# A change to a kernel

A Trainium2 kernel in Tile. Each change is traced through the code before it is run; then its result is given, and at the end why.

## The inputs

From the reference program:

~~~python
D_MODEL = 1024
BATCH = 1
SEQ = 512
DEPTH = 1
N_MEM = 256
BLOCK = 128
FOX_HEADS = 8
FOX_HD = 64
SWA_HEADS = 8
SWA_KV_HEADS = 2
SWA_HD = 64
WINDOW = 128
MEM_HEADS = 4
MEM_HD = 128
N_BRANCH = 3
PEER_HEADS = 8
N_KEYS = 128
N_EXPERTS = N_KEYS * N_KEYS
PEER_QD = 256
PEER_TOPK = 16
PEER_CHUNK = 128
EPS = 1e-6
NEG_INF = -1e30
FOX_W = FOX_HEADS * FOX_HD
SWA_W = SWA_HEADS * SWA_HD
SWA_KV_W = SWA_KV_HEADS * SWA_HD
MEM_W = MEM_HEADS * MEM_HD
IN_WIDTHS = (FOX_W, FOX_W, FOX_W, FOX_HEADS, SWA_W, SWA_KV_W, SWA_KV_W, MEM_W, N_BRANCH * D_MODEL)
IN_COLS = 3 * FOX_W + FOX_HEADS + SWA_W + 2 * SWA_KV_W + MEM_W + N_BRANCH * D_MODEL
kernel_name = 'hybrid_fox_swa_mem_peer_block'
_drawn_inputs = setup_inputs
def setup_inputs(seed: int = 0) -> dict:
    key = jax.random.key(seed)
    ks = jax.random.split(key, 25)
    L = DEPTH
    D = D_MODEL
    def nrm(k, shape, scale):
        return scale * jax.random.normal(k, shape, jnp.float32)
    return {
        'x': nrm(ks[0], (BATCH, SEQ, D), 1.0),
        'mem': nrm(ks[1], (BATCH, N_MEM, D), 1.0),
        'norm1_g': 1.0 + nrm(ks[2], (L, D), 0.02),
        'w_in': nrm(ks[3], (L, D, IN_COLS), D ** -0.5),
        'b_gate': nrm(ks[4], (L, N_BRANCH * D), 0.02),
        'b_forget': 2.0 + nrm(ks[5], (L, FOX_HEADS), 0.5),
        'fox_q_g': 1.0 + nrm(ks[6], (L, FOX_HD), 0.02),
        'fox_k_g': 1.0 + nrm(ks[7], (L, FOX_HD), 0.02),
        'swa_q_g': 1.0 + nrm(ks[8], (L, SWA_HD), 0.02),
        'swa_k_g': 1.0 + nrm(ks[9], (L, SWA_HD), 0.02),
        'swa_sinks': nrm(ks[10], (L, SWA_HEADS), 0.5),
        'mem_norm_g': 1.0 + nrm(ks[11], (L, D), 0.02),
        'w_mem_kv': nrm(ks[12], (L, D, 2 * MEM_W), D ** -0.5),
        'mem_q_g': 1.0 + nrm(ks[13], (L, MEM_HD), 0.02),
        'mem_k_g': 1.0 + nrm(ks[14], (L, MEM_HD), 0.02),
        'w_fox_o': nrm(ks[15], (L, FOX_W, D), FOX_W ** -0.5),
        'w_swa_o': nrm(ks[16], (L, SWA_W, D), SWA_W ** -0.5),
        'w_mem_o': nrm(ks[17], (L, MEM_W, D), MEM_W ** -0.5),
        'w_out': nrm(ks[18], (L, D, D), D ** -0.5),
        'norm2_g': 1.0 + nrm(ks[19], (L, D), 0.02),
        'w_peer_q': nrm(ks[20], (L, D, PEER_HEADS * PEER_QD), D ** -0.5),
        'peer_keys1': nrm(ks[21], (L, PEER_HEADS, N_KEYS, PEER_QD // 2), (PEER_QD // 2) ** -0.5),
        'peer_keys2': nrm(ks[22], (L, PEER_HEADS, N_KEYS, PEER_QD // 2), (PEER_QD // 2) ** -0.5),
        'peer_u': nrm(ks[23], (L, N_EXPERTS, D), D ** -0.5),
        'peer_v': nrm(ks[24], (L, N_EXPERTS, D), (PEER_HEADS * PEER_TOPK) ** -0.5),
    }
def setup_inputs(seed=0):
    import zlib
    import numpy as np
    out = dict(_drawn_inputs(seed))
    spreads = {}
    factors = {'norm1_g': 6.286,
     'b_gate': 8.0,
     'fox_q_g': 8.0,
     'fox_k_g': 8.0,
     'swa_q_g': 8.0,
     'swa_k_g': 8.0,
     'swa_sinks': 105.589,
     'mem_norm_g': 8.0,
     'mem_q_g': 8.0,
     'mem_k_g': 8.0,
     'norm2_g': 47.834}
    for name, (base, spread) in spreads.items():
        noise = np.random.default_rng([zlib.crc32(name.encode()), seed]).standard_normal(out[name].shape)
        drawn = base * np.exp(spread * noise) if base else spread * noise
        out[name] = jnp.asarray(drawn.astype(out[name].dtype))
    for name, factor in factors.items():
        out[name] = (out[name] * factor).astype(out[name].dtype)
    return out
~~~

## The kernel

This version passes the check below. Parts that the changes do not touch are left out, as marked.

~~~python
from contextlib import ExitStack
import concourse.bass as bass
import concourse.tile as tile
from concourse import mybir
from concourse._compat import with_exitstack
F32 = mybir.dt.float32
F32R = mybir.dt.float32r
BF16 = mybir.dt.bfloat16
I32 = mybir.dt.int32
U32 = mybir.dt.uint32
AF = mybir.ActivationFunctionType
OP = mybir.AluOpType
AX = mybir.AxisListType
S, D, NB, KC = 512, 1024, 4, 8
NMEM = 256
EPS = 1e-6
TOPK = 16
PH = 8
NK = 128
NJ = PH * TOPK
NC = 64
GROUPS = ((0,), (1, 2, 3))
BIG = 3
DENSE = (2, 3)
ND = len(DENSE)
TD = 128 * ND
FIRST_U, COVER, DURING, AFTER = 8, 24, 25, 0
PRE_U = 13
KEPT = FIRST_U + COVER
SPILT = (128 - KEPT) // 3
AMONG, UNWEIGHED = 1.0, 14
LAG = FIRST_U + COVER + DURING + AFTER
GA_LATE = 6
URING, URING_V = 6, 3
VFAR = 3
PLAIN_ROWS, V_EARLY = 12, 5
GQ_PARTS = 2
RAW_MORE = 5
STEPS_U = 4
SPARE, STEPS_N = 4, 0.95
AHD = 3
GSPLIT = 4
GT = 4
TG = 32
GK = 4
WSLOT = 4 * 264
AHEAD, ROWS_IN, MORE = 4, 5, 2
UNREAD = 36
LATER = 400
PACE = {"search": 20.0, "choose": 8.0, "rows": 3.5}
EARLY_ROWS, PER_ROW = 183, 4.6
@with_exitstack
def tile_block(ctx: ExitStack, tc: tile.TileContext, t: dict, out: bass.AP):
    nc = tc.nc
    V, A, PE, G = nc.vector, nc.scalar, nc.tensor, nc.gpsimd
    consts = ctx.enter_context(tc.tile_pool(name="consts", bufs=1))
    big = ctx.enter_context(tc.tile_pool(name="big", bufs=1))
    small = ctx.enter_context(tc.tile_pool(name="small", bufs=4))
    psum = ctx.enter_context(tc.tile_pool(name="psum", bufs=2, space=bass.MemoryType.PSUM))
    dram = ctx.enter_context(tc.tile_pool(name="dram", bufs=1, space=bass.MemoryType.DRAM))
    wp = ctx.enter_context(tc.tile_pool(name="wp", bufs=3))
    ep = ctx.enter_context(tc.tile_pool(name="ep", bufs=1, side="right"))
    BANKS = {"mm": 2, "tp": 2, "sc": 2, "tg": 1, "acc": 1}
    mixing, two = ExitStack(), []
    mixed = mixing.enter_context(tc.tile_pool(name="mixed", bufs=1, space=bass.MemoryType.PSUM))
    def bank(tag):
        return (mixed if BANKS[tag] == 1 else psum).tile([128, 512], F32, tag=tag, name=tag, bufs=BANKS[tag])
    side, credit, inside, pace = [iter(())], [0.0], [False], ["search"]
    def pump(part=1.0):
        if inside[0]:
            return
        inside[0] = True
        credit[0] += part * PACE[pace[0]]
        while credit[0] > 0:
            if pace[0] == "search":
                cost = next(side[0], None)
            else:
                with tc.high_priority(-LATER):
                    cost = next(side[0], None)
            if cost is None:
                credit[0] = 0.0
                break
            credit[0] -= cost
        inside[0] = False
    due, share = [0.0], [0.0]
    early, loads = [], [2]
    def load_raw(src, n):
        loads[0] += 1
        pool = early[0] if early and loads[0] % (RAW_MORE + 3) >= 3 else wp
        raw = pool.tile([128, WSLOT], F32, tag="raw", name="raw")
        fill(raw, src, n)
        return raw
    def fill(raw, src, n):
        if len(src.shape) == 3:
            nc.sync.dma_start(raw[:, :n].rearrange("p (c w) -> p c w", c=src.shape[0]), src.rearrange("c p w -> p c w"))
        else:
            nc.sync.dma_start(raw[:, :n], src)
    def load(src, n, w, fetch=None, cast=None):
        pump()
        raw = (fetch or load_raw)(src, n * w)
        hi = wp.tile([128, WSLOT], F32R, tag="whi", name="whi")
        (cast or A.copy)(hi[:, :n * w], raw[:, :n * w])
        return raw[:, :n * w], hi[:, :n * w], n, src.shape[0] if len(src.shape) == 3 else 1
    def rest(loaded, pool):
        raw, hi, n, c = loaded
        w = raw.shape[1]
        lo = wp.tile([128, WSLOT], F32R, tag="wlo", name="wlo")[:, :w]
# ... lines 108 to 115 left out
        return [x.rearrange("p (n w) -> p n w", n=n) for x in (hi, lo)]
    def load_split(src, n, w, pool=None, fetch=None, cast=None):
        return rest(load(src, n, w, fetch, cast), share[0] if pool is None else pool)
    def split(hi, lo, src):
        A.copy(hi, src)
        V.tensor_sub(lo, src, hi.bitcast(F32))
    def mm3(ps, l, r, first=True, last=True):
        (lh, ll), (rh, rl) = l, r
        PE.matmul(ps, lh, rh, start=first, stop=False)
        PE.matmul(ps, lh, rl, start=False, stop=False)
        PE.matmul(ps, ll, rh, start=False, stop=last)
    def small_f(n, tag, bufs=None):
        return small.tile([128, n], F32, tag=tag, name=tag, **({"bufs": bufs} if bufs else {}))
    def wide(tag, nb, dt=F32):
        slot = big.tile([128, (1 if tag == "mg0" else BIG) * D], dt, tag=tag, name=tag)
        return slot[:, :nb * D]
    def by_token(x):
        return x.rearrange("p (b d) -> p b d", d=D)
    def by_k(x):
        return x.rearrange("p (k s) -> p k s", k=KC)
    def chunks(x):
        return [x[:, k] for k in range(x.shape[1])]
    def pair(nb):
        return [by_k(wide(tag, nb, F32R)) for tag in ("hhi", "hlo")]
    xg = by_token(wide("mg0", 1))
    cst = consts.tile([128, 5, 128], F32, name="cst")
# ... lines 142 to 145 left out
    pp = pre.enter_context(tc.tile_pool(name="pp", bufs=2))
    distb = pp.tile([128, 256], BF16, name="distb", bufs=1)
    V.memset(distb, 0.0)
    unread = bank("mm")
    for _ in range(UNREAD):
        PE.matmul(unread[:, :256], distb[:, :128], distb, start=True, stop=True)
    ident, tri, caus, iota, ones = (cst[:, i] for i in range(5))
    gcol = consts.tile([128, 46], F32, name="gcol")
    tc.keep_in_program_order(nc.scalar.dma_start(gcol, t["g_cols"]))
    first_w = []
    for half in range(2):
        first_w.append(wp.tile([128, WSLOT], F32, tag="raw", name="raw"))
# ... lines 158 to 160 left out
    eps = consts.tile([128, 24], F32, name="eps")
    V.memset(eps, EPS)
    mhalf = consts.tile([128, 24], F32, name="mhalf")
    V.memset(mhalf, -0.5)
    def rsqrt_mean(ss, n, size):
        v = small.tile([128, 24], F32, tag="rsv", name="rsv")[:, :n]
        y = small.tile([128, 24], F32, tag="rsy", name="rsy")[:, :n]
        V.scalar_tensor_tensor(v, ss, 1.0 / size, eps[:, :n], op0=OP.mult, op1=OP.add)
        G.tensor_tensor(y, v, mhalf[:, :n], op=OP.pow)
        return y
    def squares(x, dst):
        junk = big.tile([128, D], BF16, tag="junk", name="junk")
        A.activation(junk[:, :x.shape[1]], x, AF.Square, accum_out=dst)
    def new_sums(parts):
        return small.tile([128, BIG, 4], F32, tag="sums", name="sums", bufs=2)[:, :, :parts]
    def factors(sums, nb):
        ss = small_f(BIG, "rss", 2)[:, :nb]
        V.reduce_sum(ss, sums[:, :nb], axis=AX.X)
        return rsqrt_mean(ss, nb, D)
    def diagonals(r, nb):
        dg = small.tile([128, BIG, 128], F32, tag="dg", name="dg", bufs=1)
        for b in range(nb):
            A.activation(dg[:, b], ident, AF.Copy, scale=r[:, b:b + 1])
        return dg
    def turn(xs, g, hi, lo, dg=None, tags=("tp", "sc")):
        w = 128 * len(xs)
        for dc in range(KC):
# ... lines 188 to 195 left out
            if lo:
                V.scalar_tensor_tensor(lo[dc], ps[:, :w], g[:, dc:dc + 1], hi[dc].bitcast(F32),
                                       op0=OP.mult, op1=OP.subtract)
    def norm_t(xs, sums, g, hi, lo, tags=("tp", "sc")):
        turn(xs, g, hi, lo, diagonals(factors(sums, len(xs)), len(xs)), tags)
    xsum = new_sums(2)
# ... lines 202 to 204 left out
    hT = [chunks(by_k(x)) for x in (ep.tile([128, D], F32R, tag="own", name="own"),
                                    pp.tile([128, D], F32R, name="ownlo", bufs=1))]
    norm_t([xg[:, 0]], xsum, g1, *hT, tags=("tp", "sc", "tp", "sc", "tg", "acc", "mm", "tp"))
    identb = consts.tile([128, 128], BF16, name="identb")
    V.tensor_copy(identb, ident)
    hb = consts.tile([128, 24], F32, name="hb")
    nc.sync.dma_start(hb, t["b_gate_cols"])
    hbh = consts.tile([128, 24], F32, name="hbh")
# ... lines 213 to 216 left out
    grow = consts.tile([128, 16], F32, name="grow")
    rows = t["g_rows"]
    nc.sync.dma_start(grow, bass.AP(tensor=rows.tensor, offset=rows.offset, ap=[[0, 128], [1, 16]]))
    b_forget, sinks = grow[:, 0:8], grow[:, 8:16]
    causb = consts.tile([128, 128], BF16, name="causb")
    V.tensor_copy(causb, caus)
    nsink = consts.tile([128, 8], F32, name="nsink")
    V.tensor_scalar(nsink, sinks, -1.0, None, op0=OP.mult)
    slope = pp.tile([128, 8, 128], BF16, name="slope", bufs=1)
    def biases():
        raw = pp.tile([128, 256], F32, tag="sq", name="dist")
        nc.sync.dma_start(raw, t["c_dist"])
        V.tensor_copy(distb, raw)
        for h in range(8):
            tc.keep_in_program_order(A.mul(slope[:, h], ident, 2.0 ** -(h + 1)))
    def gemm_nat(lhs, src, n, nb, use, more=None, fetch=None, cast=None):
# ... lines 233 to 249 left out
    def gemm_plain(lhs, src, n, use, fetch):
        ps = bank("mm")[:, :n]
# ... lines 252 to 261 left out
        use(0, ps)
    def halves(two):
        return two[:, :, :512], two[:, :, 512:]
    def gemm_tr(h, src):
        w = load_split(src, 8, 128)
        ps = bank("mm")[:, :h[0][0].shape[1]]
        for dc in range(KC):
            mm3(ps, (w[0][:, dc], w[1][:, dc]), (h[0][dc], h[1][dc]), dc == 0, dc == KC - 1)
        return ps
    def heads(lhs, src, nb, nh, hd, pad=0, n=None, also=None, fetch=None, cast=None):
        z = pp.tile([128, BIG, 4 * 66], F32, tag="qn", name="qn")
        z = z[:, :nb, :nh * (hd + pad)].rearrange("p b (h d) -> p b h d", h=nh)
        ss = small_f(BIG * 4, "hss")[:, :nb * nh]
        def use(b, ps):
            A.copy(z[:, b, :, :hd], ps[:, :nh * hd].rearrange("p (h d) -> p h d", h=nh))
            sq = pp.tile([128, 256], F32, tag="sq", name="sq")[:, :nh * hd]
            A.square(sq, ps[:, :nh * hd])
            V.reduce_sum(ss[:, b * nh:b * nh + nh], sq.rearrange("p (h d) -> p h d", h=nh), axis=AX.X)
            if also:
                also(b, ps)
# ... lines 282 to 294 left out
        per = 512 // w
# ... lines 296 to 304 left out
    def p_t(p, tiles):
        ps = bank("tp")
        for i in range(tiles):
            PE.transpose(ps[:, i * 128:(i + 1) * 128], p[:, i * 128:(i + 1) * 128], ident)
        pT = pp.tile([128, 512], F32, tag="pT", name="pT")
        A.copy(pT[:, :tiles * 128], ps[:, :tiles * 128])
        return pT
    def new_p():
        return pp.tile([128, 512], F32, tag="p", name="p")
    def new_oT(g):
        return tuple(pp.tile([128, 4, BIG * 128], F32R, tag=n, name=n, bufs=1)[:, :, :128 * len(GROUPS[g])]
                     for n in ("ohi", "olo"))
    def finish(oT, po, den, nh, hd, i0, lb):
        w = nh * hd
        V.reciprocal(den, den)
        o = pp.tile([128, 512], F32, tag="o", name="o", bufs=1)
        V.tensor_mul(o[:, :w].rearrange("p (h d) -> p h d", h=nh), po[:, :w].rearrange("p (h d) -> p h d", h=nh),
                     den[:, :, None].to_broadcast([128, nh, hd]))
        ps = bank("tp")
        for i in range(w // 128):
            PE.transpose(ps[:, i * 128:(i + 1) * 128], o[:, i * 128:(i + 1) * 128], ident)
        dst = slice(i0, i0 + w // 128), slice(lb * 128, (lb + 1) * 128)
        split(oT[0][:, dst[0], dst[1]], oT[1][:, dst[0], dst[1]], ps[:, :w].rearrange("p (u t) -> p u t", t=128))
    sv = pp.tile([128, NB, 128], F32, name="sv", bufs=1)
    skT = pp.tile([128, 1, S], F32, name="skT", bufs=1)
    xf = consts.tile([128, NB, 8], F32, name="xf")
    cum = consts.tile([128, NB, 8], F32, name="cum")
    def urgent(g):
        return tc.high_priority(LATER) if g == 0 else ExitStack()
    def skvf(g, hT):
        bl = GROUPS[g]
        nb = len(bl)
        bs = slice(bl[0], bl[0] + nb)
        def also(b, ps):
            A.copy(sv[:, bl[b]], ps[:, 128:256])
            A.copy(xf[:, bl[b]], ps[:, 256:264])
            with urgent(g):
                V.tensor_add(xf[:, bl[b]], xf[:, bl[b]], b_forget)
        first = dict(fetch=lambda src, n: first_w.pop(0), cast=V.tensor_copy) if g == 0 else {}
        skn = heads(hT, t["w_skvf"], nb, 2, 64, n=264, also=also, **first)
        tr_heads(skT[:, :, bl[0] * 128:(bl[0] + nb) * 128], skn, g_sk,
                 [lambda b: skn[:, b].rearrange("p h d -> p (h d)")])
        ab = small.tile([128, BIG, 8], F32, tag="ab", name="ab", bufs=2)[:, :nb]
        with urgent(g):
            A.activation(ab, xf[:, bs], AF.Abs)
            A.activation(ab, ab, AF.Exp, scale=-1.0)
            A.activation(ab, ab, AF.Ln, bias=1.0)
            V.scalar_tensor_tensor(xf[:, bs], xf[:, bs], 0.0, ab, op0=OP.min, op1=OP.subtract)
            ps = bank("tg")
            for i, b in enumerate(bl):
                for j in range(b):
                    PE.matmul(ps[:, i * 8:i * 8 + 8], ones, xf[:, j], start=j == 0, stop=False)
                PE.matmul(ps[:, i * 8:i * 8 + 8], tri, xf[:, b], start=b == 0, stop=True)
            V.tensor_copy(cum[:, bs].rearrange("p b h -> p (b h)"), ps[:, :nb * 8])
    def memory():
# ... lines 360 to 362 left out
        mT = [chunks(big.tile([128, BIG * D], F32R, tag=tag, name="mT")[:, :KC * NMEM].rearrange(
# ... lines 364 to 373 left out
    mkT = pp.tile([128, 4, NMEM], F32, name="mkT", bufs=1)
    mv = pp.tile([128, 2, 512], F32, name="mv", bufs=1)
    fkT, fv = {}, {}
    def new_q(g):
        return pp.tile([128, 4, BIG * 128], F32, tag="qT", name="qT", bufs=1)[:, :, :128 * len(GROUPS[g])]
    def fox_qkv(g, c, hT):
# ... lines 380 to 382 left out
        if g == 0:
            fkT[c] = pp.tile([128, 4, S], F32, tag="kT", name="kT")
# ... lines 385 to 392 left out
        for i in (c,) if g else ((0, 1) if c == 0 else ()):
            if g == 0:
                fv[i] = pp.tile([128, NB, 256], F32, tag="v", name="v")
# ... lines 396 to 398 left out
        qT = new_q(g)
        tr_heads(qT, qn, g_fq, [lambda b, h=h: qn[:, b, h, :] for h in range(4)])
        return qT
    def fox(g, c, qT, oT):
        kT, v = fkT[c], fv[c]
        for lb, qb in enumerate(GROUPS[g]):
            n = (qb + 1) * 128
            po, den = bank("acc"), small_f(4, "fden")
            for h in range(4):
# ... lines 408 to 412 left out
                V.tensor_reduce(nm, sc[:, :n], axis=AX.X, op=OP.max, negate=True)
                A.activation(p[:, :n], sc[:, :n], AF.Exp, bias=nm, accum_out=den[:, h:h + 1])
                pT = p_t(p, qb + 1)
                for k in range(qb + 1):
                    PE.matmul(po[:, h * 64:(h + 1) * 64], pT[:, k * 128:(k + 1) * 128],
                              v[:, k, h * 64:(h + 1) * 64], start=k == 0, stop=k == qb)
            finish(oT, po, den, 4, 64, 2 * c, lb)
    def window_q(g, hT):
        qT = new_q(g)
        qs = [heads(hT, t["w_nat"][6 + c], len(GROUPS[g]), 4, 64) for c in range(2)]
        for c, qn in enumerate(qs):
            tr_heads(qT[:, 2 * c:2 * c + 2], qn, g_sq,
                     [lambda b, i=i: qn[:, b, 2 * i:2 * i + 2, :].rearrange("p h d -> p (h d)") for i in range(2)])
        return qT
    def window(g, qT, oT):
        for lb, qb in enumerate(GROUPS[g]):
            nt = 2 if qb else 1
            lo, n = 256 - nt * 128, nt * 128
            po, den = bank("acc"), small_f(8, "wden")
            for c in range(4):
                pump(0.5)
                sc = [bank("sc") for _ in range(2)]
                for i in range(2):
                    PE.matmul(sc[i][:, :n], slope[:, c + 4 * i], distb[:, lo:], start=True, stop=False)
                for i in range(2):
                    PE.matmul(sc[i][:, :n], qT[i * 64:i * 64 + 64, c, lb * 128:(lb + 1) * 128],
                              skT[i * 64:i * 64 + 64, 0, (qb + 1) * 128 - n:(qb + 1) * 128],
                              start=False, stop=True)
                nm, es, p = small_f(2, "nm"), small_f(2, "es"), new_p()
                for i in range(2):
                    V.tensor_reduce(nm[:, i:i + 1], sc[i][:, :n], axis=AX.X, op=OP.max, negate=True)
                V.tensor_tensor(nm, nm, nsink[:, c:c + 5:4], op=OP.min)
                V.tensor_sub(es, nm, nsink[:, c:c + 5:4])
                A.activation(es, es, AF.Exp)
                for i in range(2):
                    A.activation(p[:, i * n:(i + 1) * n], sc[i][:, :n], AF.Exp, bias=nm[:, i:i + 1],
# ... lines 449 to 451 left out
                for i in range(2):
                    cols = slice(c * 128 + i * 64, c * 128 + i * 64 + 64)
                    for k in range(nt):
                        PE.matmul(po[:, cols], pT[:, (i * nt + k) * 128:(i * nt + k + 1) * 128],
                                  sv[:, qb - nt + 1 + k, i * 64:i * 64 + 64], start=k == 0, stop=k == nt - 1)
            finish(oT, po, den, 8, 64, 0, lb)
    def memory_q(g, hT):
        qT = new_q(g)
        qs = [heads(hT, t["w_nat"][8 + c], len(GROUPS[g]), 2, 128) for c in range(2)]
        for c, qn in enumerate(qs):
            tr_heads(qT[:, 2 * c:2 * c + 2], qn, g_mq, [lambda b, h=h: qn[:, b, h, :] for h in range(2)])
        return qT
    def recall(g, qT, oT):
        for lb in range(len(GROUPS[g])):
            po, den = bank("acc"), small_f(4, "fden")
            for i in range(2):
                pump(0.5)
                sc = bank("sc").rearrange("p (g k) -> p g k", g=2)
                nm, p = small_f(2, "nm"), new_p()
                for j in range(2):
                    PE.matmul(sc[:, j], qT[:, 2 * i + j, lb * 128:(lb + 1) * 128], mkT[:, 2 * i + j, :],
                              start=True, stop=True)
                V.tensor_reduce(nm, sc, axis=AX.X, op=OP.max, negate=True)
                for j in range(2):
                    A.activation(p[:, j * 256:(j + 1) * 256], sc[:, j], AF.Exp, bias=nm[:, j:j + 1],
                                 accum_out=den[:, 2 * i + j:2 * i + j + 1])
                pT = p_t(p, 4)
                for j in range(2):
                    h = 2 * i + j
                    for k in range(2):
                        PE.matmul(po[:, h * 128:(h + 1) * 128], pT[:, (2 * j + k) * 128:(2 * j + k + 1) * 128],
                                  mv[:, k, h * 128:(h + 1) * 128], start=k == 0, stop=k == 1)
            finish(oT, po, den, 4, 128, 0, lb)
    def new_g(w):
        return pp.tile([128, BIG * 128], F32, tag="g", name="g", bufs=KC)[:, :w]
    def gates(g, i, hT, ccs=range(4)):
        gs = []
        for cc in ccs:
            c0 = 8 * i + 2 * cc
            if len(GROUPS[g]) == 1:
                bias = pp.tile([128, 256], F32, tag="sq", name="bias")
                for c in range(2):
                    A.activation(bias[:, c * 128:(c + 1) * 128], ident, AF.Copy, scale=hb[:, c0 + c:c0 + c + 1])
                gs.append(new_g(256))
                gemm_nat(hT, halves(t["w_tr"][c0:c0 + 2]), 256, 1,
                         lambda b, ps: A.activation(gs[-1], ps, AF.Tanh, scale=0.5), more=bias)
                continue
            for c in range(2):
                ps = gemm_tr(hT, t["w_tr"][c0 + c])
                gs.append(new_g(ps.shape[1]))
                A.activation(gs[-1], ps, AF.Tanh, bias=hbh[:, c0 + c:c0 + c + 1], scale=0.5)
        return gs
    def branch(grp, i, merged, oT, gs):
        def gated(dst, g, ps):
            if i == 0:
                V.scalar_tensor_tensor(dst, g, 1.0, ps, op0=OP.add, op1=OP.mult)
            else:
                V.scalar_tensor_tensor(g, g, 1.0, ps, op0=OP.add, op1=OP.mult)
                V.tensor_add(dst, dst, g)
        for cc in range(4):
            wo = load_split(t["w_o"][4 * i + cc], 4, 256)
            if len(GROUPS[grp]) == 1:
                ps = bank("mm")[:, :256]
                for kc in range(4):
                    mm3(ps, (oT[0][:, kc, :], oT[1][:, kc, :]), (wo[0][:, kc], wo[1][:, kc]), kc == 0, kc == 3)
                gated(merged[:, cc * 256:(cc + 1) * 256], gs[cc], ps)
                continue
            for c in range(2):
                ps = bank("mm")[:, :oT[0].shape[2]]
                cols = slice(c * 128, c * 128 + 128)
                for kc in range(4):
                    mm3(ps, (wo[0][:, kc, cols], wo[1][:, kc, cols]), (oT[0][:, kc, :], oT[1][:, kc, :]),
                        kc == 0, kc == 3)
                gated(by_k(merged)[:, 2 * cc + c], gs[2 * cc + c], ps)
    def rows_in_psum():
        mixing.close()
        pool = ctx.enter_context(tc.tile_pool(name="two", bufs=1, space=bass.MemoryType.PSUM))
        two.append(pool.tile([128, D], F32, name="two"))
        assert done[0] >= NJ
        share[0] = 1.0
    def mixers(g, hT):
        nb = len(GROUPS[g])
        skvf(g, hT)
        oT = new_oT(g)
        qT = fox_qkv(g, 0, hT)
        if g == 0:
            memory()
            biases()
        fox(g, 0, qT, oT)
        qT = fox_qkv(g, 1, hT)
        fox(g, 1, qT, oT)
        merged = wide(f"mg{g}", nb)
        gs = gates(g, 0, hT)
        qT = window_q(g, hT)
        branch(g, 0, merged, oT, gs)
        oT = new_oT(g)
        window(g, qT, oT)
        gs = gates(g, 1, hT)
        qT = memory_q(g, hT)
        branch(g, 1, merged, oT, gs)
        oT = new_oT(g)
        recall(g, qT, oT)
        if g:
            rows_in_psum()
        gs = gates(g, 2, hT)
        if g == 0:
            get_x()
        branch(g, 2, merged, oT, gs)
        mT = [by_k(ep.tile([128, D], F32, tag="own", name="own"))] if nb == 1 else pair(nb)
        if nb == 1:
            for q in range(2):
                ps = bank("tp")
                for i in range(4):
                    PE.transpose(ps[:, i * 128:(i + 1) * 128], merged[:, (4 * q + i) * 128:(4 * q + i + 1) * 128], ident)
                ps, dst = ps.rearrange("p (k s) -> p k s", k=4), slice(4 * q, 4 * q + 4)
                A.activation(mT[0][:, dst], ps, AF.Copy, scale=0.5)
        else:
            for ct, src in enumerate(chunks(by_k(merged))):
                A.activation(mT[0][:, ct], src, AF.Copy, scale=0.5)
                V.scalar_tensor_tensor(mT[1][:, ct], src, 0.5, mT[0][:, ct].bitcast(F32),
                                       op0=OP.mult, op1=OP.subtract)
        mT = [chunks(x) for x in mT]
        x1, sums = by_token(wide(f"mg{g}", nb)), new_sums(4)
        for c in range(4):
            xs = [new_g(256) for _ in range(nb)]
            cols = slice(c * 256, c * 256 + 256)
            for lb, b in enumerate(GROUPS[g]):
                nc.sync.dma_start(xs[lb], t["x"][b * 128:(b + 1) * 128, cols])
            def use(b, ps):
                V.tensor_add(x1[:, b, cols], xs[b], ps)
                squares(x1[:, b, cols], sums[:, b, c:c + 1])
            if nb == 1:
                gemm_plain(mT[0], t["w_out"][c], 256, use, load_raw)
            else:
                gemm_nat(mT, t["w_out"][c], 256, nb, use)
        return x1, sums
    x1, gate, acts, eidx, chosen, h2n = {}, {}, {}, {}, {}, {}
    rstd = ep.tile([128, NB], F32, name="rstd")
    for b in (0, 1):
        eidx[b] = ep.tile([128, NJ], I32, name=f"eidx{b}")
        acts[b] = ep.tile([128, NJ], F32, name=f"acts{b}")
    gates_of = [ep.tile([128, len(bl), TOPK, PH], F32, name=f"gate{g}") for g, bl in enumerate(GROUPS)]
    for g, bl in enumerate(GROUPS):
        for i, b in enumerate(bl):
            gate[b] = gates_of[g][:, i].rearrange("p s h -> p (s h)")
            if b in DENSE:
                chosen[b] = [ep.tile([128, NJ], F32, name=f"e{i}_{b}") for i in (1, 2)]
    class Found:
        def __init__(self, pool, nb):
            self.ids = [pool.tile([128, nb, PH, TOPK], U32, name=f"ids{i}") for i in range(2)]
            self.best = pool.tile([128, nb, PH, TOPK], F32, name="best")
            self.pos = pool.tile([128, nb, PH, TOPK], U32, name="pos")
    ROWS = ((0, 1, 16, 0), (1, 3, 8, 16), (4, 4, 4, 40), (8, 8, 1, 56))
    def search(qq, h2T, f, nb, fetch=None):
        def top16(v, i, src, n):
            tmp = qq.tile([128, 128], F32, tag="tmp", name="tmp")
            V.max(v[:, 0:8], src)
            V.max_index(i[:, 0:8], v[:, 0:8], src)
            V.match_replace(tmp[:, :n], v[:, 0:8], src, -3.0e38)
            V.max(v[:, 8:16], tmp[:, :n])
            V.max_index(i[:, 8:16], v[:, 8:16], tmp[:, :n])
        pairs = {}
        def candidates(v12):
            cand = qq.tile([128, nb, NC], F32, tag="cand", name="cand")
            for i0, ni, nj, c0 in ROWS:
                G.tensor_tensor(cand[:, :, c0:c0 + ni * nj].rearrange("p b (i j) -> p b i j", j=nj),
                                v12[:, :, 0, i0:i0 + ni, None].to_broadcast([128, nb, ni, nj]),
                                v12[:, :, 1, None, :nj].to_broadcast([128, nb, ni, nj]), op=OP.add)
            return cand
        def top_pairs(h):
            if h not in pairs:
                return
            cand = pairs.pop(h)
            for b in range(nb):
                top16(f.best[:, b, h], f.pos[:, b, h], cand[:, b], NC)
                yield 1.2
        def scores(h):
            s = []
            keys = qq.tile([128, 2, NK], F32, tag="keys", name="keys")
            nc.sync.dma_start(keys, t["keysT"][:, 2 * h:2 * h + 2])
            qp = qq.tile([128, 2, 128 * nb], F32, tag="qp", name="qp")
# ... lines 633 to 643 left out
            for half in range(2):
# ... lines 645 to 648 left out
                sc = qq.tile([128, nb, NK], F32, tag="s", name="s", bufs=2 * (deep + 1))
# ... lines 650 to 654 left out
        for h in range(PH):
# ... lines 656 to 658 left out
            v12 = qq.tile([128, nb, 2, TOPK], F32, tag="v12", name="v12")
# ... lines 660 to 666 left out
    def weigh(pool, f, g):
        nb = len(GROUPS[g])
        ex = pool.tile([128, nb, PH, TOPK], F32, name="ex")
        V.tensor_sub(ex, f.best, f.best[:, :, :, 0:1].to_broadcast([128, nb, PH, TOPK]))
        for b in range(nb):
            bf = ex[:, b].rearrange("p h s -> p (h s)")
            A.activation(bf, bf, AF.Exp, scale=rstd[:, GROUPS[g][b]:GROUPS[g][b] + 1])
        yield 0.4
        den = small.tile([128, BIG * PH], F32, tag="gden", name="gden", bufs=1)[:, :nb * PH]
        dv = den.rearrange("p (b h) -> p b h", b=nb)
        V.reduce_sum(dv, ex, axis=AX.X)
        V.reciprocal(den, den)
        for b in range(nb):
            V.tensor_mul(gates_of[g][:, b].rearrange("p s h -> p h s"), ex[:, b],
                         dv[:, b, :, None].to_broadcast([128, PH, TOPK]))
        yield 1.0
    def iota_of(pool):
        x = pool.tile([128, TOPK * NJ // 2], F32, name="iota_k")
        nc.sync.dma_start(x, t["c_iota_k"])
        return x.bitcast(BF16).rearrange("p (k s) -> p k s", k=TOPK)
    def choose(bp, f, lb, iota_k, dst):
        def new(tag, dt=F32):
            return bp.tile([128, PH, TOPK], dt, tag=tag, name=tag)
        sh, p3, p2, ri, rj = new("sh", U32), new("p3"), new("p2"), new("ri"), new("rj")
        V.tensor_scalar(sh, f.pos[:, lb], 3, None, op0=OP.logical_shift_right)
        V.tensor_scalar(p3, sh, -1.0, 0.0, op0=OP.add, op1=OP.max)
        V.tensor_scalar(sh, f.pos[:, lb], 2, None, op0=OP.logical_shift_right)
        V.tensor_copy(p2, f.pos[:, lb])
        yield 0.6
        V.scalar_tensor_tensor(p3, sh, -6.0, p3, op0=OP.add, op1=OP.max)
        V.scalar_tensor_tensor(ri, p2, -48.0, p3, op0=OP.add, op1=OP.max)
        yield 0.4
        V.tensor_scalar(rj, ri, 4.0, 24.0, op0=OP.mult, op1=OP.add)
        V.tensor_scalar(p3, ri, 8.0, 8.0, op0=OP.mult, op1=OP.add)
        V.scalar_tensor_tensor(rj, ri, 16.0, rj, op0=OP.mult, op1=OP.min)
        yield 0.6
        V.scalar_tensor_tensor(rj, ri, 48.0, rj, op0=OP.add, op1=OP.min)
        V.tensor_tensor(rj, rj, p3, op=OP.min)
        V.tensor_sub(rj, p2, rj)
        for i, r in enumerate((ri, rj)):
            yield 0.6
            rb = bp.tile([128, TOPK, PH], BF16, tag="rb", name="rb")
            V.tensor_copy(rb, r.rearrange("p h s -> p s h"))
            idb = bp.tile([128, TOPK, PH], BF16, tag="idb", name="idb")
            V.tensor_copy(idb, f.ids[i][:, lb].rearrange("p h k -> p k h"))
            hot = bp.tile([128, TOPK, TOPK, PH], BF16, tag="hot", name="hot")
            hv = hot.rearrange("p k s h -> p k (s h)")
            V.tensor_tensor(hv, rb.rearrange("p s h -> p (s h)")[:, None, :].to_broadcast([128, TOPK, NJ]),
                            iota_k, op=OP.is_equal)
            yield 1.6
            V.tensor_tensor(hot, hot, idb[:, :, None, :].to_broadcast([128, TOPK, TOPK, PH]), op=OP.mult)
            yield 1.4
            for n in (8, 4, 2):
                V.tensor_add(hv[:, :n], hv[:, :n], hv[:, n:2 * n])
            V.tensor_add(dst[i], hv[:, 0], hv[:, 1])
            yield 1.4
    def numbers_of(pool, f, lb, b, iota_k):
        g2r = pool.tile([128, D], F32, name="g2r")
        row = t["g2_row"]
        nc.sync.dma_start(g2r, bass.AP(tensor=row.tensor, offset=row.offset, ap=[[0, 128], [1, D]]))
        e = [pool.tile([128, NJ], F32, tag=f"e{i}", name=f"e{i}") for i in range(2)]
        yield from choose(pool, f, lb, iota_k, e)
        V.scalar_tensor_tensor(e[0], e[0], float(NK), e[1], op0=OP.mult, op1=OP.add)
        V.tensor_copy(eidx[b], e[0])
        if b == 0:
            h2n[0] = h2n[1] = ep.tile([128, D], F32, tag="own", name="own")
        V.scalar_tensor_tensor(h2n[b], x1[b], rstd[:, b:b + 1], g2r, op0=OP.mult, op1=OP.mult)
        yield 1.3
    JOBS = [(b, tab, j) for b in (0, 1) for tab in "uv" for j in range(NJ)]
    known, issued, done, ahead, flying, rpool = [2 * NJ], [0], [0], [AHEAD], {}, []
    begun_v = set()
    def step(apart=False):
        while issued[0] < min(known[0], done[0] + ahead[0] + 1):
# ... lines 740 to 742 left out
            if ahead[0] > AHEAD and n % (ROWS_IN + MORE) >= ROWS_IN:
                r = wp.tile([128, WSLOT], F32, tag="raw", name="row")[:, :D]
            else:
                r = rpool[0].tile([128, D], F32, tag="row", name="row", bufs=ROWS_IN)
            G.indirect_dma_start(out=r, out_offset=None, in_=t["peer_" + tab],
                                 in_offset=bass.IndirectOffsetOnAxis(ap=eidx[b][:, j:j + 1], axis=0))
            flying[n] = r
        n = done[0]
        done[0] += 1
        b, tab, j = JOBS[n]
        r, c = flying.pop(n), slice(j, j + 1)
        if tab == "u" and b and j == 0:
            A.copy(two[0], h2n[b])
        if tab == "u" and apart:
            G.tensor_tensor(r, r, h2n[b], op=OP.mult)
            A.activation(r, r, AF.Copy, accum_out=acts[b][:, c])
        elif tab == "u":
            scr = big.tile([128, D], BF16, tag="junk", name="scr")
            tc.keep_in_program_order(
                V.scalar_tensor_tensor(scr, r, 1.0, two[0] if b else h2n[b], op0=OP.mult, op1=OP.mult,
                                       accum_out=acts[b][:, c]))
        elif apart:
            tc.keep_in_program_order(A.activation(r, r, AF.Copy, scale=acts[b][:, c]))
            G.tensor_tensor(x1[b], x1[b], r, op=OP.add)
        elif not two:
            tc.keep_in_program_order(
                V.scalar_tensor_tensor(x1[b], r, acts[b][:, c], x1[b], op0=OP.mult, op1=OP.add))
        elif b not in begun_v:
            begun_v.add(b)
            tc.keep_in_program_order(V.tensor_scalar(two[0], r, acts[b][:, c], None, op0=OP.mult))
        else:
            tc.keep_in_program_order(
                V.scalar_tensor_tensor(two[0], r, acts[b][:, c], two[0], op0=OP.mult, op1=OP.add))
        if j == NJ - 1:
            if tab == "u":
                A.activation(acts[b], acts[b], AF.Gelu)
                V.tensor_mul(acts[b], acts[b], gate[b])
            else:
                V.tensor_add(x1[b], x1[b], two[0])
    def beside():
        kept = ExitStack()
        f = Found(kept.enter_context(tc.tile_pool(name="ia", bufs=1, side="right")), 1)
        with tc.tile_pool(name="qa", bufs=2, side="right") as qq:
            h2T = chunks(qq.tile([128, KC, 128], F32, name="aT", bufs=1))
            turn([x1[0]], g2, h2T, None)
            V.tensor_copy(rstd[:, 0:1], factors(sums, 1))
            yield 0.0
            lent, turns = by_token(wide("mg1", BIG)), [0]
            def fetch(src, n):
                i = turns[0] % (BIG + 1)
                turns[0] += 1
                raw = lent[:, i] if i < BIG else qq.tile([128, D], F32, tag="raw", name="raw", bufs=1)
                fill(raw, src, n)
                return raw
            yield from search(qq, h2T, f, 1, fetch)
        pace[0] = "choose"
        share[0] = 0.0
        with tc.tile_pool(name="ca", bufs=1, side="right") as pool:
            iota_k = iota_of(pool)
            yield from weigh(pool, f, 0)
            yield from numbers_of(pool, f, 0, 0, iota_k)
        kept.close()
        pace[0], share[0] = "rows", 0.0
        credit[0] += 20.0
        rpool.append(ctx.enter_context(tc.tile_pool(name="rows", bufs=1, side="right")))
        while done[0] < EARLY_ROWS:
            step()
            yield 1.4
    later = []
    def get_x():
        xg, xsum = by_token(wide("mg1", BIG)), new_sums(1)
        for lb, b in enumerate(GROUPS[1]):
            nc.sync.dma_start(xg[:, lb], t["x"][b * 128:(b + 1) * 128])
            squares(xg[:, lb], xsum[:, lb])
        hT = [chunks(x) for x in pair(BIG)]
        norm_t([xg[:, b] for b in range(BIG)], xsum, g1, *hT)
        later.append(hT)
    with tc.tile_pool(name="ra", bufs=RAW_MORE, side="right") as ra:
        early.append(ra)
        xb, sums = mixers(0, hT)
        early.pop()
    x1[0] = xb[:, 0]
    hT, = later
    side[0] = beside()
    next(side[0])
    share[0] = 0.5
    xb, sums = mixers(1, hT)
    side[0] = iter(())
    for lb, b in enumerate(GROUPS[1]):
        x1[b] = xb[:, lb]
    pre.close()
    dp = ctx.enter_context(tc.tile_pool(name="dp", bufs=2))
    build = ExitStack()
    found = build.enter_context(tc.tile_pool(name="ib", bufs=1))
    gq, acc, late, v_raw, u_raw = {}, {}, [], {}, {}
    soon = dp.tile([128, LAG + 1 - GA_LATE, TD], F32, name="ga", bufs=1)
    def ga(k):
        return ga_run(k, 1)[:, 0]
    def ga_run(k, n):
        s, edge = k % (LAG + 1), LAG + 1 - GA_LATE
        return soon[:, s:min(s + n, edge)] if s < edge else late[0][:, s - edge:min(s - edge + n, GA_LATE)]
    def fetch_u(k):
        if k < PRE_U:
            u_raw[k] = soon[:, 4 * k:4 * k + 4].rearrange("p a b -> p (a b)")
            tc.keep_in_program_order(nc.sync.dma_start(u_raw[k], t["uT"][k]))
            return
        s = (k - PRE_U) % URING if k < LAG else (k - LAG + 1 + (LAG - 1 - PRE_U) % URING) % URING_V
# ... lines 850 to 858 left out
    def fetch_u_to(k):
        while u_next[0] <= min(k, NK - 1):
            fetch_u(u_next[0])
            u_next[0] += 1
    def split_u(k):
        return k > LAG
    def dense_u(k):
# ... lines 866 to 868 left out
        if split_u(k):
            if k % 2:
                hi, lo = (gp[0].tile([128, D], F32R, tag=tag, name=tag, bufs=1) for tag in ("uhi", "ulo"))
# ... lines 872 to 884 left out
        ps = bank("mm")
# ... lines 886 to 891 left out
    h2f = chunks(dp.tile([128, KC, TD], F32, tag="h2f", name="h2f", bufs=1))
    halves_u = []
    k_u, share[0] = 0, 0.0
    with tc.tile_pool(name="qb", bufs=2) as qq:
# ... lines 896 to 914 left out
    cp = build.enter_context(tc.tile_pool(name="cp", bufs=1))
    ctx.enter_context(tc.manual_schedule(engines={mybir.EngineType.Pool, mybir.EngineType.DVE, mybir.EngineType.PE}))
    gd = [dram.tile([128, NK // GK, 128 // TG, GK * TG], F32, name=f"gd{i}") for i in range(ND)]
# ... lines 918 to 922 left out
    def turn_block(i):
        ps = turned
        b = DENSE[i]
        for k, src in enumerate((*chosen[b], gate[b])):
            PE.transpose(ps[:, k * 128:(k + 1) * 128], src, ident)
        eT = sp.tile([128, 3, 128], F32, tag="eT", name="eT", bufs=2)
        A.copy(eT.rearrange("p a b -> p (a b)"), ps[:, :384])
        slots[i] = eT
    def tokens(n):
        i, q = divmod(n, 128 // GT)
        return i, q * GT, slice(q * GT, (q + 1) * GT)
    def build_sides(n):
        i, _, ts = tokens(n)
        eT = slots[i]
        o = sp.tile([128, 2, GT, NK], F32, tag="o", name="o", bufs=AHD + 1)
        V.tensor_tensor(o, numbers[:, None, None, :].to_broadcast([128, 2, GT, NK]),
                        eT[:, :2, ts, None].to_broadcast([128, 2, GT, NK]), op=OP.is_equal)
        for u in range(GT):
            A.activation(o[:, 0, u], o[:, 0, u], AF.Copy, scale=eT[:, 2, ts.start + u:ts.start + u + 1])
        sides[n] = o
    def spread(n):
        i, t0, _ = tokens(n)
        o = sides.pop(n)
        if t0 % TG == 0:
            stage[0] = [wp.tile([128, WSLOT], F32, tag=tag, name="st")[:, :SPILT * TG].rearrange(
                "p (k t) -> p k t", t=TG) for tag in (("whi", "wlo") * 3)[n // (TG // GT) % 2 * 3:][:3]]
        ps = bank("sc").rearrange("p (t k) -> p t k", t=4)
# ... lines 950 to 962 left out
    def get_gates(k, part):
        k -= k % GK
        if not KEPT <= k < NK or not 0 <= part < GQ_PARTS:
            return
        if part == 0:
            gq["raw"] = gp[0].tile([128, ND, 128 // TG, GK * TG], F32, tag="gq", name="gq")
            gq[k] = gq["raw"].rearrange("p i g (k t) -> p (i g) k t", k=GK)
        n = ND * (128 // TG) // GQ_PARTS
        i, g = divmod(part * n, 128 // TG)
        tc.keep_in_program_order(
            nc.sync.dma_start(gq["raw"][:, i, g:g + n].rearrange("p g k -> p (g k)"),
                              gd[i][:, k // GK, g:g + n].rearrange("p g k -> p (g k)")))
    def fetch_v(k):
        if k < NK:
            pool, n = (gp[0], 1) if k % SPARE == SPARE - 1 else (wp, None)
            tag = "last" if n else "raw"
            raw = pool.tile([128, D if n else WSLOT], F32, tag=tag, name=tag, **({"bufs": n} if n else {}))
            v_raw[k] = raw[:, :D]
            nc.sync.dma_start(v_raw[k], t["peer_v"][k * NK:(k + 1) * NK])
    def operands(k):
# ... lines 983 to 996 left out
        ah = gp[0].tile([128, TD], F32R, tag="ah", name="ah")
        al = gp[0].tile([128, TD], F32R, tag="al", name="al")
        A.copy(ah, a)
        hi = wp.tile([128, WSLOT], F32R, tag="whi", name="whi")[:, :D]
# ... lines 1001 to 1005 left out
    def dense_v(k, w, ah, al):
        if k == 0:
            tags = ["tp", "tp", "sc", "sc"]
            for i in range(ND):
                for hf in range(2):
                    acc[i, hf] = bank(tags.pop())
        for i in range(ND):
            tok = slice(i * 128, i * 128 + 128)
            for hf in range(2):
                d = slice(hf * 512, hf * 512 + 512)
                mm3(acc[i, hf], (ah[:, tok], al[:, tok]), (w[0][:, d], w[1][:, d]), k == 0, k == NK - 1)
    NBAT = ND * 128 // GT
    PER = 128 // GT
# ... lines 1019 to 1033 left out
    lp = ctx.enter_context(tc.tile_pool(name="late", bufs=1))
    late.append(lp.tile([128, GA_LATE, TD], F32, name="late"))
    spreading = ExitStack()
    sp = spreading.enter_context(tc.tile_pool(name="sp", bufs=1))
# ... lines 1038 to 1057 left out
        for _ in range(STEPS_U):
# ... lines 1059 to 1064 left out
    for _ in tile_u or ():
        pass
    share[0] = 0.0
    spreading.close()
    gp = [ctx.enter_context(tc.tile_pool(name="gp", bufs=2))]
# ... lines 1070 to 1080 left out
    halves_u.append(dp.tile([128, 2, D], F32R, tag="h2f", name="u2", bufs=1))
# ... lines 1082 to 1106 left out
def _layout(i):
# ... lines 1108 to 1110 left out
    def chunks(w, width):
        k, n = w.shape
        return np.ascontiguousarray(
            w.reshape(k // 128, 128, n // width, width).transpose(2, 1, 0, 3)).reshape(n // width, 128, -1)
    def halves(w, width):
        return np.stack([chunks(w[:512], width), chunks(w[512:], width)], axis=1)
# ... lines 1117 to 1141 left out
    def col(v, n):
        return np.concatenate([v] * n + [np.ones(128 - n * len(v), f)])[:, None]
# ... lines 1144 to 1158 left out
    def words(v):
        half = (v.astype(f).view(np.uint32) >> 16).astype(np.uint16)
        return np.tile(half.view(f)[None], (128, 1))
# ... lines 1162 to 1164 left out
def kernel(**inputs):
# ... lines 1166 to 1170 left out
    for name, a in _layout(inputs).items():
        arrays[f"in_{name}_dram"] = a
        aps[name] = nc.dram_tensor(f"in_{name}_dram", a.shape, mybir.dt.from_np(a.dtype), kind="ExternalInput").ap()
    res = nc.dram_tensor("out_0_dram", (S, D), F32, kind="ExternalOutput").ap()
# ... lines 1175 to 1179 left out
~~~

## The check

Each version is built for the chip and then run in the instruction-level simulator with its race detector on. The run must end, and the outputs must be finite and agree with the reference within bounds. A version can fail by a data race, a semaphore race, a deadlock, NaN or inf, wrong values, a read of memory that it has not written, or a refusal by the build. The simulator fills memory that was never written with NaN and refuses most reads of bytes that still belong to an earlier tile. Tile gives a tile its slot at its first write; tiles of one tag take their slots in the order in which the code first writes them, while other ready work may be reordered; a deadlock over slots is found when the kernel is built.

## Change 1, to the kernel above

~~~diff
--- before.py
+++ after.py
@@ -47,8 +47,8 @@
 AHEAD, ROWS_IN, MORE = 4, 5, 2
 UNREAD = 36
 LATER = 400
-PACE = {"search": 20.0, "choose": 8.0, "rows": 3.5}
-EARLY_ROWS, PER_ROW = 183, 4.6
+PACE = {"search": 20.0, "choose": 8.0, "rows": 4.0}
+EARLY_ROWS, PER_ROW, SHARED = 203, 4.6, 0.67
 @with_exitstack
 def tile_block(ctx: ExitStack, tc: tile.TileContext, t: dict, out: bass.AP):
     nc = tc.nc
@@ -60,11 +60,31 @@
     dram = ctx.enter_context(tc.tile_pool(name="dram", bufs=1, space=bass.MemoryType.DRAM))
     wp = ctx.enter_context(tc.tile_pool(name="wp", bufs=3))
     ep = ctx.enter_context(tc.tile_pool(name="ep", bufs=1, side="right"))
-    BANKS = {"mm": 2, "tp": 2, "sc": 2, "tg": 1, "acc": 1}
-    mixing, two = ExitStack(), []
-    mixed = mixing.enter_context(tc.tile_pool(name="mixed", bufs=1, space=bass.MemoryType.PSUM))
+    alone, two, phase, asked = ExitStack(), [], [0], [0]
+    more_banks = alone.enter_context(tc.tile_pool(name="alone", bufs=1, space=bass.MemoryType.PSUM))
     def bank(tag):
-        return (mixed if BANKS[tag] == 1 else psum).tile([128, 512], F32, tag=tag, name=tag, bufs=BANKS[tag])
+        pool, n = psum, 2
+        if tag == "sc":
+            asked[0] += 1
+            other = asked[0] % 2
+            n = 1
+            if phase[0] == 0 and other:
+                pool, tag = more_banks, "sd"
+            elif phase[0] == 2 and other:
+                tag = "acc"
+        elif tag == "tg":
+            if phase[0] == 0:
+                pool, n = more_banks, 1
+            else:
+                tag = "tp"
+        elif tag == "acc":
+            n = 1
+        return pool.tile([128, 512], F32, tag=tag, name=tag, bufs=n)
+    def rows_in_psum():
+        alone.close()
+        pool = ctx.enter_context(tc.tile_pool(name="two", bufs=1, space=bass.MemoryType.PSUM))
+        two.append(pool.tile([128, D], F32, name="two"))
+        phase[0] = 1
     side, credit, inside, pace = [iter(())], [0.0], [False], ["search"]
     def pump(part=1.0):
         if inside[0]:
@@ -431,21 +451,20 @@
             po, den = bank("acc"), small_f(8, "wden")
             for c in range(4):
                 pump(0.5)
-                sc = [bank("sc") for _ in range(2)]
+                ps = bank("sc")
+                sc = [ps[:, i * n:(i + 1) * n] for i in range(2)]
                 for i in range(2):
-                    PE.matmul(sc[i][:, :n], slope[:, c + 4 * i], distb[:, lo:], start=True, stop=False)
-                for i in range(2):
-                    PE.matmul(sc[i][:, :n], qT[i * 64:i * 64 + 64, c, lb * 128:(lb + 1) * 128],
+                    PE.matmul(sc[i], slope[:, c + 4 * i], distb[:, lo:], start=True, stop=False)
+                    PE.matmul(sc[i], qT[i * 64:i * 64 + 64, c, lb * 128:(lb + 1) * 128],
                               skT[i * 64:i * 64 + 64, 0, (qb + 1) * 128 - n:(qb + 1) * 128],
                               start=False, stop=True)
                 nm, es, p = small_f(2, "nm"), small_f(2, "es"), new_p()
-                for i in range(2):
-                    V.tensor_reduce(nm[:, i:i + 1], sc[i][:, :n], axis=AX.X, op=OP.max, negate=True)
+                V.tensor_reduce(nm, ps[:, :2 * n].rearrange("p (i k) -> p i k", i=2), axis=AX.X, op=OP.max, negate=True)
                 V.tensor_tensor(nm, nm, nsink[:, c:c + 5:4], op=OP.min)
                 V.tensor_sub(es, nm, nsink[:, c:c + 5:4])
                 A.activation(es, es, AF.Exp)
                 for i in range(2):
-                    A.activation(p[:, i * n:(i + 1) * n], sc[i][:, :n], AF.Exp, bias=nm[:, i:i + 1],
+                    A.activation(p[:, i * n:(i + 1) * n], sc[i], AF.Exp, bias=nm[:, i:i + 1],
                                  accum_out=den[:, 2 * c + i:2 * c + i + 1])
                 V.tensor_add(den[:, 2 * c:2 * c + 2], den[:, 2 * c:2 * c + 2], es)
                 pT = p_t(p, 2 * nt)
@@ -523,12 +542,6 @@
                     mm3(ps, (wo[0][:, kc, cols], wo[1][:, kc, cols]), (oT[0][:, kc, :], oT[1][:, kc, :]),
                         kc == 0, kc == 3)
                 gated(by_k(merged)[:, 2 * cc + c], gs[2 * cc + c], ps)
-    def rows_in_psum():
-        mixing.close()
-        pool = ctx.enter_context(tc.tile_pool(name="two", bufs=1, space=bass.MemoryType.PSUM))
-        two.append(pool.tile([128, D], F32, name="two"))
-        assert done[0] >= NJ
-        share[0] = 1.0
     def mixers(g, hT):
         nb = len(GROUPS[g])
         skvf(g, hT)
@@ -551,8 +564,6 @@
         branch(g, 1, merged, oT, gs)
         oT = new_oT(g)
         recall(g, qT, oT)
-        if g:
-            rows_in_psum()
         gs = gates(g, 2, hT)
         if g == 0:
             get_x()
@@ -728,8 +739,7 @@
         yield from choose(pool, f, lb, iota_k, e)
         V.scalar_tensor_tensor(e[0], e[0], float(NK), e[1], op0=OP.mult, op1=OP.add)
         V.tensor_copy(eidx[b], e[0])
-        if b == 0:
-            h2n[0] = h2n[1] = ep.tile([128, D], F32, tag="own", name="own")
+        h2n[b] = ep.tile([128, D], F32, tag="own", name="own") if b else two[0]
         V.scalar_tensor_tensor(h2n[b], x1[b], rstd[:, b:b + 1], g2r, op0=OP.mult, op1=OP.mult)
         yield 1.3
     JOBS = [(b, tab, j) for b in (0, 1) for tab in "uv" for j in range(NJ)]
@@ -759,14 +769,11 @@
         elif tab == "u":
             scr = big.tile([128, D], BF16, tag="junk", name="scr")
             tc.keep_in_program_order(
-                V.scalar_tensor_tensor(scr, r, 1.0, two[0] if b else h2n[b], op0=OP.mult, op1=OP.mult,
+                V.scalar_tensor_tensor(scr, r, 1.0, two[0], op0=OP.mult, op1=OP.mult,
                                        accum_out=acts[b][:, c]))
         elif apart:
             tc.keep_in_program_order(A.activation(r, r, AF.Copy, scale=acts[b][:, c]))
             G.tensor_tensor(x1[b], x1[b], r, op=OP.add)
-        elif not two:
-            tc.keep_in_program_order(
-                V.scalar_tensor_tensor(x1[b], r, acts[b][:, c], x1[b], op0=OP.mult, op1=OP.add))
         elif b not in begun_v:
             begun_v.add(b)
             tc.keep_in_program_order(V.tensor_scalar(two[0], r, acts[b][:, c], None, op0=OP.mult))
@@ -802,7 +809,7 @@
             yield from weigh(pool, f, 0)
             yield from numbers_of(pool, f, 0, 0, iota_k)
         kept.close()
-        pace[0], share[0] = "rows", 0.0
+        pace[0], share[0] = "rows", SHARED
         credit[0] += 20.0
         rpool.append(ctx.enter_context(tc.tile_pool(name="rows", bufs=1, side="right")))
         while done[0] < EARLY_ROWS:
@@ -823,11 +830,13 @@
         early.pop()
     x1[0] = xb[:, 0]
     hT, = later
+    rows_in_psum()
     side[0] = beside()
     next(side[0])
     share[0] = 0.5
     xb, sums = mixers(1, hT)
     side[0] = iter(())
+    phase[0], share[0] = 2, 0.0
     for lb, b in enumerate(GROUPS[1]):
         x1[b] = xb[:, lb]
     pre.close()
~~~

### Trace

1. Hunks in order.
- Constants: "rows" pace 4.0, `EARLY_ROWS` 203, new `SHARED`.
- `bank`: pool `alone` (tags `sd`, `tg`) replaces `mixed`; `sc` and `acc` get one slot in `psum`; phase 1 maps `tg` to `tp`; phase 2 alternates `sc` and `acc`. `rows_in_psum` moves up without its assert.
- `window`: both heads' scores share one bank, columns `i*n:(i+1)*n`; matmuls reordered; one reduce.
- Old `rows_in_psum` and its call in `mixers` are removed.
- `numbers_of`: `h2n[0]` becomes `two[0]` (PSUM); `h2n[1]` a new `own` tile.
- `step`: u rows read `two[0]`; the `not two` branch is removed.
- `beside`: `share[0] = SHARED`.
- Top level: `rows_in_psum()` before `beside()`; phase 2 after `mixers(1)`.

2. PSUM space. Pool `psum`: mm 2 + tp 2 + sc 1 + acc 1 = 6 banks. Phase 0 adds `sd` and `tg`: 8. After `alone.close()`, `two` is [128, 1024] fp32 = 4096 B = 2 banks: 8. The total fits in each phase.

3. Slots in phases 0 and 1. The first `norm_t` asks tp, sc, tp, sc, tg, acc, mm, tp. `asked` = 1 gives `sd`, `asked` = 2 gives `sc`. Each tile is evacuated inside its `dc` trip. In phase 1, `window` holds `po` (acc) plus one `sc` per `c`; `sc` is read by the reduce and two Exp before trip c+1 writes it. `skvf(1)` takes `tp` for the cumulative sum and frees it with `V.tensor_copy(cum...)`. The generator `search` is interleaved by `pump`; whether it holds an `sc` bank across a yield lies in lines left out (`scores`, `search`).

4. Slots in phase 2. `dense_v` pops sc, sc, tp, tp. Two consecutive `sc` requests have opposite parity, so one lands on `sc` and one on `acc`: four distinct slots live together. `spread` alternates likewise. The origin of `turned` is left out.

5. Written-bits in `window`. With qb=1, n=256: sc[0] is columns 0:256, sc[1] 256:512; with qb=0, n=128: 0:128 and 128:256. Order: slope0 (start), q0 (accumulate, stop), slope1 (start), q1. Slope1's start clears bits over the bank after group 0 is finished and leaves its data. The Trainium skill, page "PSUM — Partial Sum Buffer", says matmuls complete in program order and that the start flag clears bits only. The sums are right if that order is kept. The reduce view `p (i k) -> p i k` gives [128, 2] into `nm`, matching.

6. Row tiles in that bank. Does the shared bank bring two row tiles together? q0 reads partitions 0:64 of `qT` and `skT`; q1 reads 64:128. The Trainium skill, page "TensorE: Matmul & The Clock Gate", says the row position follows the operands' start partition, so q0 is row tile 0 and q1 row tile 64, both of K=64. Both write all 128 output partitions of `ps`. Before the change they wrote `sc[0]` and `sc[1]`, two live tiles, hence two banks; that explains `[bank("sc") for _ in range(2)]`. The Trainium skill, page "PSUM — Partial Sum Buffer", says different row tiles must not access one bank at once, that software has to synchronise them, and that such writes collide. Tile gives two TensorE instructions queue order only. Between q0 and q1 stands slope1, with `slope[:, c+4*i]` on all 128 partitions. It occupies every row group, so on the array it may keep q0 and q1 apart. No semaphore joins q0 to slope1, or slope1 to q1, though, and each of those neighbours is also a different row tile writing the same bank and quadrants. Slope0 followed by q0 existed before on one bank, on the same columns; q0 against q1 on one bank is new. The first meeting is `window(0)`, qb=0, c=0: q0 into 0:128, q1 into 128:256. Whether a full-array matmul in between counts as synchronisation is not stated, and no printed line orders the pair.

7. `two[0]` as `h2n[0]`. Writer: `V.scalar_tensor_tensor(h2n[b], x1[b], rstd, g2r, ...)`, an fp32 VectorE write to PSUM, legal. `rows_in_psum()` runs before `beside()`, so `two[0]` exists. Jobs 0..127 are (0, u) and read `two[0]` as the single PSUM input. At j=127 Gelu runs. Job 128, (0, v, 0), is not in `begun_v` and overwrites `two[0]` with `r * acts`; Tile orders that behind the readers traced earlier. The non-`apart` jobs among 129..255 accumulate with `two[0]` as one input and the output. Job 255 adds `two[0]` into `x1[0]`. Job 256 does `A.copy(two[0], h2n[1])`, traced after that add.

8. Accumulation and `apart`. Before, v rows issued before `two` existed went into `x1[0]`, later ones into `two[0]`; now all non-apart rows go to `two[0]`, and the total is the same. `apart` with a u row runs `G.tensor_tensor(r, r, h2n[b])`; for b=0 that would put PSUM on GpSimd. The early loop calls `step()` without `apart`. The danger needs `done` below 128 when `mixers(1)` ends, the condition the removed assert guarded. The pace rises from 3.5 to 4.0 per pump at 1.4 per row, so more rows are done than in the version where the assert held earlier in `mixers(1)`. Later callers are left out.

9. Tag `own`, one slot: hT, then `mT` of group 0, then `h2n[1]`. `mT` is last read by `gemm_plain` in `mixers(0)`. `h2n[1]` is written in `numbers_of` for b=1 before job 256 reads it, provided `known` gates those jobs, as its value `2 * NJ` indicates.

10. `share[0]`. It is now 0.67 during rows rather than 0.0, and `share[0] = 1.0` is gone. A share of 1.0 and 0.5 ran before through `rest`, whose use of it is left out; only the engine for the low half appears to move. `x1[0]` lives in `mg0` and is untouched by `mixers(1)`.

11. Weighing. Space, slot counts, written-bits and the life of `two[0]` close on printed lines. The open item is step 6: writes from row tiles 0 and 64 now land in one bank with only queue order between them, first in `window(0)`, ahead of any phase 1 slot trouble. The interposed full-array matmul may be accepted as separation, which leaves a real chance of a pass; a slot deadlock on the single `sc` through unseen lines would show at build but is only possible. The forecast is a PSUM bank conflict reported as a data race.

Verdict before the run: it fails with a data race (chance of passing: 42 in 100).

### Result

The version failed with a data race.

~~~text
PsumBankConflict: PSUM bank conflict (core 0): PE WRITE(sd_1429) and the earlier PE WRITE(sd_1429) both use PSUM bank 6, partitions 0-31, and nothing orders them: the earlier instruction is PE instruction #705 and engine PE is only synchronized with PE instructions through #685. PSUM collision: two Tensor Engine matmuls from different row tiles (stationary operands at SBUF partitions 0 and 64, tiling mode 64x128) write the same PSUM bank quadrant (partitions 0-127 and 0-127) without ordering. The PE array runs different row tiles of one tiling mode concurrently; on trn2 this is NRT error 1004 (PSUM_COLLISION) at 4 or more fp32 columns per matmul and silently wrong sums at 1-2 columns.
Prior Instruction I-1431 :  PE Matmult wait:S[Activation_49]>=144 out=[dt.float32@sd_1429_set:[[512, 128], [1, 128]]] in=[dt.float32@skT_200_set:[[512, 64], [1, 128]], dt.float32@qT_1240_set:[[1536, 64], [1, 128]]] start_tensor_calc=False stop_tensor_calc=True tile_size=(64, 128) tile_position=(0, 0) 
Current Instruction I-1433 :  PE Matmult out=[dt.float32@sd_1429_set+128:[[512, 128], [1, 128]]] in=[dt.float32@skT_200_set+32768:[[512, 64], [1, 128]], dt.float32@qT_1240_set+98304:[[1536, 64], [1, 128]]] start_tensor_calc=False stop_tensor_calc=True tile_size=(64, 128) tile_position=(64, 0)  update:S[PE_49]+=3
~~~

## Trying a fix

Step 6 found this fault: I-1431 is q0, I-1433 is q1, `sd_1429` is the shared `ps`, and #705 against #685 shows the missing order. A repair must make PE wait for q0; a per-head reduce supplies that inside one bank.

~~~diff
--- before.py
+++ after.py
@@ -454,4 +454,5 @@
                 ps = bank("sc")
                 sc = [ps[:, i * n:(i + 1) * n] for i in range(2)]
+                nm, es, p = small_f(2, "nm"), small_f(2, "es"), new_p()
                 for i in range(2):
                     PE.matmul(sc[i], slope[:, c + 4 * i], distb[:, lo:], start=True, stop=False)
@@ -459,6 +460,5 @@
                               skT[i * 64:i * 64 + 64, 0, (qb + 1) * 128 - n:(qb + 1) * 128],
                               start=False, stop=True)
-                nm, es, p = small_f(2, "nm"), small_f(2, "es"), new_p()
-                V.tensor_reduce(nm, ps[:, :2 * n].rearrange("p (i k) -> p i k", i=2), axis=AX.X, op=OP.max, negate=True)
+                    V.tensor_reduce(nm[:, i:i + 1], sc[i], axis=AX.X, op=OP.max, negate=True)
                 V.tensor_tensor(nm, nm, nsink[:, c:c + 5:4], op=OP.min)
                 V.tensor_sub(es, nm, nsink[:, c:c + 5:4])
~~~

The reduce of head 0 waits for q0. Slope1 writes the same bank of the same tile from another engine, so Tile makes it wait for that reduce, and q1 follows slope1. This orders q0 before q1 even though their columns differ. Slot counts and PSUM space are unchanged. The remaining risk is a second fault in phase 1 or 2, such as the single `sc` slot in left-out lines; that keeps the forecast below certainty. Chance of passing: 80 in 100.

The patched version passed the check.

The run confirms that no unordered row-tile writes are reported and that no second fault appeared; the patched version was not run on a chip. The patch cures the fault: PE now waits through VectorE for q0. It gives up the merged reduce: head 1's matmuls now start only after head 0's reduce. "A repair must make PE wait for q0" is false: two live tiles in two banks would also keep the pair apart. The old line alone would not serve here, since phase 1 gives `sc` one slot and the old form in `window(1)` holds both heads' tiles at once; that form was not run.

## Why change 1 failed

The rule comes from the message and from the PSUM page cited in step 6: different row tiles of one tiling mode must not write one bank quadrant unordered, and software has to synchronise them. Before the change `[bank("sc") for _ in range(2)]` kept the two heads in two banks. By that page such a collision on a chip gives an error; whether the interposed `slope` matmul would keep this pair apart on silicon was not tested.

The trace in hindsight. Step 6 decided it. One remark in step 6 is false: it counts the `slope` matmul as one more conflicting row tile beside q0 and q1. The message limits the collision to row tiles of one tiling mode, and the patched version still has a `slope` matmul followed by a score matmul in one bank with queue order alone. The result settles the doubt left in steps 6 and 11: the full-array `slope` matmul in between does not count as ordering in the check. The patched version, which differs only in `window`, settles for the simulator the doubts on the single `sc` slot (step 3), `apart` with `two[0]` (step 8) and `share[0]` (step 10). Steps 3, 4, 8, 9 and 10 rested partly on left-out lines, so step 11 says too much where it holds that slot counts and the life of `two[0]` close on printed lines.

To carry over. When a change packs two matmul outputs into one PSUM bank on the same 32-partition quadrant, check the start partitions of their operands: matmuls from different row tiles of one tiling mode need separate PSUM banks, or a wait or an explicit drain that orders them, such as a wait through another engine's read of the bank, and another matmul issued between them is not counted as ordering.
